# A change to a kernel

A Trainium2 kernel in Tile. Each change is traced through the code before it is run; then its result is given, and at the end why.

## The inputs

From the reference program:

~~~python
D_MODEL = 2048
BATCH = 1
SEQ = 1024
DEPTH = 1
N_MIXERS = 3
EXPAND = 2
D_INNER = EXPAND * D_MODEL
CHUNK = 128
A_GROUPS = 8
A_GROUP_DIM = D_INNER // A_GROUPS
B_GROUPS = 8
B_GROUP_DIM = D_INNER // B_GROUPS
POOL_WINDOWS = (2, 4, 8, 16)
C_GROUPS = len(POOL_WINDOWS)
C_GROUP_DIM = D_INNER // C_GROUPS
EPS = 1e-6
kernel_name = "hybrid_gmlp_fnet_pool_encoder"
_drawn_inputs = setup_inputs
def setup_inputs(seed: int = 0) -> dict:
    key = jax.random.key(seed)
    ks = jax.random.split(key, 20)
    na, nb, nc = _layers_of_kind(0), _layers_of_kind(1), _layers_of_kind(2)
    f32 = jnp.float32
    nrm = lambda k, shape, s: jax.random.normal(k, shape, f32) * s
    din = D_MODEL ** -0.5
    dout = D_INNER ** -0.5
    return {
        "x": jax.random.normal(ks[0], (BATCH, SEQ, D_MODEL), f32),
        "a_norm": 1.0 + nrm(ks[1], (na, D_MODEL), 0.05),
        "a_w_in": nrm(ks[2], (na, D_MODEL, 3 * D_INNER), din),
        "a_v_gain": 1.0 + nrm(ks[3], (na, D_INNER), 0.05),
        "a_w_s": nrm(ks[4], (na, A_GROUPS, CHUNK, CHUNK), 0.5 * CHUNK ** -0.5),
        "a_b_s": 1.0 + nrm(ks[5], (na, A_GROUPS, CHUNK), 0.1),
        "a_w_out": nrm(ks[6], (na, D_INNER, D_MODEL), dout),
        "b_norm": 1.0 + nrm(ks[7], (nb, D_MODEL), 0.05),
        "b_w_in": nrm(ks[8], (nb, D_MODEL, 2 * D_INNER), din),
        "b_w_mix": nrm(ks[9], (nb, B_GROUPS, B_GROUP_DIM, B_GROUP_DIM), B_GROUP_DIM ** -0.5),
        "b_w_out": nrm(ks[10], (nb, D_INNER, D_MODEL), dout),
        "c_norm": 1.0 + nrm(ks[11], (nc, D_MODEL), 0.05),
        "c_w_in": nrm(ks[12], (nc, D_MODEL, 2 * D_INNER), din),
        "c_w_mix": nrm(ks[13], (nc, C_GROUPS, C_GROUP_DIM, C_GROUP_DIM), C_GROUP_DIM ** -0.5),
        "c_scale": 1.0 + nrm(ks[14], (nc, D_INNER), 0.1),
        "c_w_out": nrm(ks[15], (nc, D_INNER, D_MODEL), dout),
        "final_norm": 1.0 + nrm(ks[16], (D_MODEL,), 0.05),
    }
def setup_inputs(seed=0):
    import zlib
    import numpy as np
    out = dict(_drawn_inputs(seed))
    spreads = {}
    factors = {'a_v_gain': 6.355}
    for name, (base, spread) in spreads.items():
        noise = np.random.default_rng([zlib.crc32(name.encode()), seed]).standard_normal(out[name].shape)
        drawn = base * np.exp(spread * noise) if base else spread * noise
        out[name] = __import__('jax').numpy.asarray(drawn.astype(out[name].dtype))
    for name, factor in factors.items():
        out[name] = (out[name] * factor).astype(out[name].dtype)
    return out
~~~

## The kernel

This version passes the check below.

~~~python
from contextlib import ExitStack
import concourse.bass as bass
import concourse.tile as tile
from concourse import mybir
from concourse._compat import with_exitstack
F32 = mybir.dt.float32
F32R = mybir.dt.float32r
AF = mybir.ActivationFunctionType
ALU = mybir.AluOpType
PSUM = bass.MemoryType.PSUM
DRAM = bass.MemoryType.DRAM
P = 128
EPS = 1e-6
A_OF = {1: (11, 1, 22), 2: (21, 1, 22), 3: (11,), 4: (22,), 5: (11, 1, 12), 6: (21, -1, 11), 7: (12, -1, 22)}
B_OF = {1: (11, 1, 22), 2: (11,), 3: (12, -1, 22), 4: (21, -1, 11), 5: (22,), 6: (11, 1, 12), 7: (21, 1, 22)}
IN_ORDER = (1, 2, 5, 4, 3, 7, 6)
OUT_ORDER = (3, 5, 2, 4, 1, 7, 6)
TO_C = {1: ((11, 1), (22, 1)), 2: ((21, 1), (22, -1)), 3: ((12, 1), (22, 1)), 4: ((11, 1), (21, 1)),
        5: ((12, 1), (11, -1)), 6: ((22, 1),), 7: ((11, 1),)}
DONE_AFTER = {3: (), 5: (12,), 2: (), 4: (21,), 1: (), 7: (11,), 6: (22,)}
@with_exitstack
def gmlp_kernel(ctx, tc, x, xT, g_in, w_in, gain, wsT, bsT, w_out, fnorm, out):
    nc = tc.nc
    S, D = x.shape
    E = w_out.shape[0]
    NCH = S // P
    HCH = NCH // 2
    HT = S // 2
    G = wsT.shape[0]
    C = E // G
    CB = C // P
    JI = D // P // 4
    JO = E // P // 4
    NV = G // 2
    AHEAD, LOADS = 2, 3
    main = ctx.enter_context(tc.tile_pool(name="main", bufs=1))
    ps = ctx.enter_context(tc.tile_pool(name="ps", bufs=1, space=PSUM))
    dram = ctx.enter_context(tc.tile_pool(name="dram", bufs=1, space=DRAM))
    SLOTS = {"big": 25, "hl": 6, "sum": 3, "ax": 16}
    def slot(tag, name, dt=F32):
        return main.tile([P, 2, C], dt, tag=tag, name=name, bufs=SLOTS[tag])
    def bank_set(n, name):
        return [ps.tile([P, 2, 512], F32, tag=f"set{n}_{t}", name=f"{name}_{t}") for t in range(2)]
    def const(shape, name):
        return main.tile(shape, F32, tag=name, name=name)
    g_sb = const([P, D // P], "g_sb")
    nc.gpsimd.dma_start(out=g_sb, in_=g_in)
    bs_sb = const([P, G], "bs_sb")
    nc.gpsimd.dma_start(out=bs_sb, in_=bsT)
    mhalf = const([P, NCH], "mhalf")
    nc.gpsimd.memset(mhalf, -0.5)
    ws_sb = const([P, G, P], "ws_sb")
    nc.gpsimd.dma_start(out=ws_sb, in_=wsT.rearrange("g q p -> q g p"))
    rv = const([P, NCH], "rv")
    ssv = const([P, NCH, G], "ssv")
    ssv_t = const([P, NCH], "ssv_t")
    def inv_rms(ss, width, r):
        m = main.tile([P, ss.shape[1]], F32, tag="m_inv", name="m_inv", bufs=2)
        nc.vector.tensor_scalar(out=m, in0=ss, scalar1=1.0 / width, scalar2=EPS, op0=ALU.mult, op1=ALU.add)
        nc.gpsimd.tensor_tensor(out=r, in0=m, in1=mhalf[:, : ss.shape[1]], op=ALU.pow)
    def split(raw, hi, lo):
        nc.scalar.activation(out=hi, in_=raw, func=AF.Copy)
        nc.vector.tensor_tensor(out=lo, in0=raw, in1=hi.bitcast(F32), op=ALU.subtract)
    def mm3(acc, ah, al, bh, bl, start, stop, on=False):
        nc.tensor.matmul(out=acc, lhsT=ah, rhs=bh, start=start, stop=False, skip_group_check=on)
        nc.tensor.matmul(out=acc, lhsT=ah, rhs=bl, start=False, stop=False, skip_group_check=on)
        nc.tensor.matmul(out=acc, lhsT=al, rhs=bh, start=False, stop=stop, skip_group_check=on)
    def combine(of, load, tag, name):
        if len(of) == 1:
            return load(of[0])
        a, b = load(of[0]), load(of[2])
        s = slot("sum", name)
        nc.vector.tensor_tensor(out=s, in0=a, in1=b, op=ALU.add if of[1] > 0 else ALU.subtract)
        return s
    strips = [((E + 2 * i * C), (E + (2 * i + 1) * C)) for i in range(NV)]
    strips += [(g * C, 2 * E + g * C) for g in range(G)]
    outs = [(0, C), (2 * C, 3 * C)]
    steps = [("in", s, p, j) for s in range(len(strips)) for p in IN_ORDER for j in range(JI)]
    n_in = len(steps)
    steps += [("out", s, p, j) for p in OUT_ORDER for s in range(len(outs)) for j in range(JO)]
    v_dram = [[dram.tile([P, HCH, C], F32, tag=f"v{g}_{h}", name=f"v{g}_{h}") for h in range(2)] for g in range(G)]
    y_dram = [[dram.tile([P, CB, HT], F32, tag=f"y{g}_{h}", name=f"y{g}_{h}") for h in range(2)] for g in range(G)]
    a_dram = {(p, j): [dram.tile([P, 2, HT], F32, tag=f"a{p}_{j}{l}", name=f"a{p}_{j}{l}") for l in "hl"]
              for p in IN_ORDER for j in range(JI)}
    wraw, yraw, wparts, aparts = {}, {}, {}, {}
    hx = {}
    def load_w(step, block):
        kind, s, p, j = step
        mat, cols, n = (w_in, strips, JI) if kind == "in" else (w_out, outs, JO)
        cached = kind == "in" and s > 0
        key = (kind, s, 0 if cached else p, block, j)
        if key not in wraw:
            k = ((block // 10 - 1) * n + j) * 2 * P
            col = cols[s][block % 10 - 1]
            wraw[key] = slot("big", "w_raw")
            nc.sync.dma_start(
                out=wraw[key], in_=mat[k:k + 2 * P, col:col + C].rearrange("(u p) c -> p u c", p=P))
        return wraw[key]
    def load_y(step, block):
        _, _, p, j = step
        key = (p, block, j)
        if key not in yraw:
            g, b = divmod(((block % 10 - 1) * JO + j) * 2, CB)
            yraw[key] = slot("big", "y_raw")
            nc.gpsimd.dma_start(out=yraw[key], in_=y_dram[g][block // 10 - 1][:, b:b + 2, :])
        return yraw[key]
    def prefetch(i):
        if i >= len(steps):
            return
        kind, s, p, j = step = steps[i]
        for block in B_OF[p][::2]:
            load_w(step, block)
        if kind == "in" and s > 0:
            parts = [slot("big", f"a_{l}", F32R) for l in ("hi", "lo")]
            for t, d in zip(parts, a_dram[p, j]):
                nc.sync.dma_start(out=t.bitcast(F32), in_=d)
            aparts[i] = parts
        if kind == "out" and s == 0:
            for block in A_OF[p][::2]:
                load_y(step, block)
    normal = set()
    def h_block(step, block):
        key = ((block % 10 - 1) * JI + step[3], block // 10 - 1)
        t = hx[key]
        if key not in normal:
            normal.add(key)
            for u in range(2):
                k = key[0] * 2 + u
                nc.vector.scalar_tensor_tensor(
                    out=t[:, u], in0=t[:, u], scalar=g_sb[:, k:k + 1], in1=r_b[:, key[1]],
                    op0=ALU.mult, op1=ALU.mult)
        return t
    def feed(i):
        if i >= len(steps):
            return
        kind, s, p, j = step = steps[i]
        first = kind == "in" and s == 0
        if first or (kind == "out" and s == 0):
            load = h_block if first else load_y
            raw = combine(A_OF[p], lambda b: load(step, b), "sum", "a_sum")
            parts = [slot("ax", f"a_{l}", F32R) for l in ("hi", "lo")]
            split(raw, *parts)
            aparts[i] = parts
            if first:
                for t, d in zip(parts, a_dram[p, j]):
                    nc.gpsimd.dma_start(out=d, in_=t.bitcast(F32))
        elif kind == "out":
            aparts[i] = aparts[i - JO]
        raw = combine(B_OF[p], lambda b: load_w(step, b), "sum", "w_sum")
        wparts[i] = [slot("hl", f"w_{l}", F32R) for l in ("hi", "lo")]
        split(raw, *wparts[i])
    todo = []
    def work(n):
        for _ in range(min(n, len(todo))):
            todo.pop(0)()
    ones = slot("sum", "ones")
    nc.vector.memset(ones[:, 0, :P], 1.0)
    ss_x = bank_set(0, "ss_x")[0]
    order_x = [(jj, h) for j in range(JI) for jj in (j, JI + j) for h in range(2)]
    for n, (jj, h) in enumerate(order_x):
        t = hx[jj, h] = slot("big", "x_t")
        nc.sync.dma_start(
            out=t, in_=xT[jj * 2 * P:(jj + 1) * 2 * P, h * HT:(h + 1) * HT].rearrange("(u p) c -> p u c", p=P))
        sq = slot("ax", "sq_x")
        nc.scalar.activation(out=sq, in_=t, func=AF.Square)
        for u in range(2):
            nc.tensor.matmul(out=ss_x[:, h], lhsT=ones[:, 0, :P], rhs=sq[:, u], start=n < 2 and u == 0,
                             stop=n >= len(order_x) - 2 and u == 1)
    for i in range(LOADS):
        prefetch(i)
    m_x, r_b, t_x = slot("ax", "m_x"), slot("sum", "r_b"), slot("ax", "t_x")
    nc.vector.tensor_scalar(out=m_x, in0=ss_x, scalar1=1.0 / D, scalar2=EPS, op0=ALU.mult, op1=ALU.add)
    nc.scalar.activation(out=t_x, in_=m_x, func=AF.Sqrt)
    nc.vector.reciprocal(out=r_b, in_=t_x)
    nc.vector.tensor_tensor(out=t_x, in0=r_b, in1=r_b, op=ALU.mult)
    nc.vector.scalar_tensor_tensor(out=t_x, in0=t_x, scalar=-0.5, in1=m_x, op0=ALU.mult, op1=ALU.mult)
    nc.vector.scalar_tensor_tensor(out=r_b, in0=t_x, scalar=1.5, in1=r_b, op0=ALU.add, op1=ALU.mult)
    def finish_v(g, half, t, v, gains):
        sq = slot("ax", "sq_v")
        for c in range(2):
            n = half * HCH + 2 * t + c
            nc.scalar.activation(out=sq[:, c], in_=v[:, c], func=AF.Square, accum_out=ssv[:, n, g:g + 1])
            nc.vector.tensor_tensor(out=v[:, c], in0=v[:, c], in1=gains[:, g % 2], op=ALU.mult)
        nc.gpsimd.dma_start(out=v_dram[g][half][:, 2 * t:2 * t + 2], in_=v)
    def finish_rv():
        nc.vector.tensor_reduce(out=ssv_t, in_=ssv, axis=mybir.AxisListType.X, op=ALU.add)
        inv_rms(ssv_t, E, rv)
    Q = 32
    spatial = {}
    def prepare_spatial(g, c):
        vr = slot("ax", "v_raw")
        h, t = divmod(c, 2)
        nc.gpsimd.dma_start(out=vr, in_=v_dram[g][h][:, 2 * t:2 * t + 2])
        vp = [slot("ax", f"v_{l}", F32R) for l in ("hi", "lo")]
        split(vr, *vp)
        if c % 2 == 0:
            spatial["w"] = slot("ax", "ws_hl", F32R).rearrange("p a (l b) -> p a l b", l=4)
        ws = spatial["w"]
        for u in range(2):
            n = 2 * c + u
            at = 2 * (c % 2) + u
            wh, wl = ws[:, 0, at], ws[:, 1, at]
            nc.scalar.activation(out=wh, in_=ws_sb[:, g], func=AF.Copy, scale=rv[:, n:n + 1])
            nc.vector.scalar_tensor_tensor(
                out=wl, in0=ws_sb[:, g], scalar=rv[:, n:n + 1], in1=wh.bitcast(F32),
                op0=ALU.mult, op1=ALU.subtract)
            spatial[n] = wh, wl, vp[0][:, u], vp[1][:, u]
    def apply_spatial(g, n_set, prod):
        for half in range(2):
            banks = bank_set(n_set, f"sv{g}_{half}")
            for m in range(HCH):
                sv = banks[m // 2][:, m % 2]
                wh, wl, vh, vl = spatial[half * HCH + m]
                mm3(sv, wh, wl, vh, vl, True, True)
                y = prod[half][m // 2][:, m % 2]
                nc.vector.scalar_tensor_tensor(
                    out=y, in0=sv, scalar=bs_sb[:, g:g + 1], in1=y, op0=ALU.add, op1=ALU.mult)
            for t in range(2):
                todo.append(lambda half=half, t=t: finish_y(g, half, t, prod[half][t], 0))
                todo.append(lambda half=half, t=t: finish_y(g, half, t, prod[half][t], 1))
    yts = {}
    def finish_y(g, half, t, y, c):
        if c == 0:
            yts[0] = slot("ax", "y_t").rearrange("p a (b c) -> p (a b) c", c=2 * P)
        yt = yts[0]
        yv = y[:, c].rearrange("t (b q c) -> t b q c", b=CB, q=P // Q)
        for i in range(P // Q):
            for q in range(P // Q):
                nc.vector.transpose(
                    out=yt[q * Q:(q + 1) * Q, :, c * P + i * Q:c * P + (i + 1) * Q],
                    in_=yv[i * Q:(i + 1) * Q, :, q, :])
        if c == 1:
            nc.gpsimd.dma_start(out=y_dram[g][half][:, :, 2 * t * P:2 * (t + 1) * P], in_=yt)
    def products(i, banks, fresh):
        _, _, p, j = steps[i]
        (ah, al), (bh, bl) = aparts[i], wparts[i]
        last = j == (JI if i < n_in else JO) - 1
        for u in range(2):
            for m in range(HCH):
                t = slice(m * P, (m + 1) * P)
                mm3(banks[m // 2][:, m % 2], ah[:, u, t], al[:, u, t], bh[:, u], bl[:, u],
                    fresh and j == 0 and u == 0, last and u == 1, not fresh)
    def advance(i):
        prefetch(i + LOADS)
        feed(i + AHEAD)
    for i in range(AHEAD):
        feed(i)
    i = 0
    pending = None
    for s in range(len(strips)):
        is_v = s < NV
        g = s - NV
        a, b = s % 2, (s + 1) % 2
        sets, cs, gains = {}, {}, None
        if is_v:
            gains = slot("ax", "gain_b")
            nc.gpsimd.dma_start(
                out=gains.rearrange("p a b -> p (a b)"),
                in_=gain[:, 2 * s * C:2 * (s + 1) * C].broadcast_to([P, 2 * C]))
        def act(block, t, src, s=s, g=g, is_v=is_v, cs=cs, gains=gains):
            half, n = block // 10 - 1, block % 10 - 1
            d = cs[block][t]
            nc.scalar.activation(out=d, in_=src, func=AF.Gelu_apprx_tanh if is_v or n == 0 else AF.Silu)
            if is_v:
                todo.append(lambda: finish_v(2 * s + n, half, t, d, gains))
            elif block in (11, 22):
                u = cs[10 * (half + 1) + 1][t]
                gt = cs[10 * (half + 1) + 2][t]
                todo.append(lambda: nc.vector.tensor_tensor(out=u, in0=u, in1=gt, op=ALU.mult))
        def end_of(p, banks, cs=cs, act=act):
            for t in range(2):
                if p == 1:
                    if t == 0:
                        cs[22] = [slot("ax", f"u{t}") for t in range(2)]
                    todo.append(lambda t=t: nc.scalar.activation(out=cs[22][t], in_=banks[t], func=AF.Copy))
                elif p in (2, 5):
                    todo.append(lambda t=t: nc.vector.tensor_tensor(
                        out=cs[22][t], in0=cs[22][t], in1=banks[t], op=ALU.subtract))
                elif p in (4, 3):
                    block = 21 if p == 4 else 12
                    if t == 0:
                        cs[block] = [slot("ax", f"c{block}_{t}") for t in range(2)]
                    todo.append(lambda t=t, block=block: act(block, t, banks[t]))
                else:
                    block = 11 if p == 7 else 22
                    if t == 0 and p == 7:
                        cs[11] = [slot("ax", f"c11_{t}") for t in range(2)]
                    def last(t=t, block=block):
                        nc.vector.tensor_tensor(out=cs[block][t], in0=cs[22][t], in1=banks[t], op=ALU.add)
                        act(block, t, cs[block][t])
                    todo.append(last)
        for p in IN_ORDER:
            fresh = p in (1, 2, 5)
            if fresh:
                sets[p] = bank_set(b if p == 2 else a, f"m{p}")
            chain = sets[{4: 2, 7: 2, 3: 5, 6: 5}.get(p, p)]
            if p == 2 and pending is not None:
                apply_spatial(*pending)
                pending = None
            for j in range(JI):
                advance(i)
                products(i, chain, fresh)
                if p == 1 and s > NV:
                    prepare_spatial(g - 1, j)
                work(3)
                i += 1
            end_of(p, chain)
            if p == 2 and s == NV:
                todo.append(finish_rv)
        if not is_v:
            pending = g, a ^ 1 if s + 1 == len(strips) else a, [[cs[11][t] for t in range(2)], [cs[21][t] for t in range(2)]]
    NB = D // C
    sso = [main.tile([P, HCH, NB], F32, tag=f"sso{h}", name=f"sso{h}") for h in range(2)]
    acc = {}
    fn_b = []
    finished = []
    def init_acc(s, block):
        if (s, block) in acc:
            return
        acc[s, block] = [slot("big", f"o{block}_{t}") for t in range(2)]
        col = outs[s][block % 10 - 1]
        for t in range(2):
            r0 = ((block // 10 - 1) * HCH + 2 * t) * P
            nc.gpsimd.dma_start(
                out=acc[s, block][t], in_=x[r0:r0 + 2 * P, col:col + C].rearrange("(u p) c -> p u c", p=P))
    def add_to(s, p, t, banks):
        for block, sign in TO_C[p]:
            d = acc[s, block][t]
            nc.vector.tensor_tensor(out=d, in0=d, in1=banks[t], op=ALU.add if sign > 0 else ALU.subtract)
    def squares(s, block, t):
        n = outs[s][block % 10 - 1] // C
        h = block // 10 - 1
        sq = slot("sum", "sq_o")
        for c in range(2):
            nc.scalar.activation(out=sq[:, c], in_=acc[s, block][t][:, c], func=AF.Square,
                                 accum_out=sso[h][:, 2 * t + c, n:n + 1])
    def times_fn(s, block, t):
        n = outs[s][block % 10 - 1] // C
        for c in range(2):
            d = acc[s, block][t][:, c]
            nc.vector.tensor_tensor(out=d, in0=d, in1=fn_b[n // 2][:, n % 2], op=ALU.mult)
    def finish_rows(h, m):
        ss = main.tile([P, 1], F32, tag="ss", name="ss", bufs=4)
        ro = main.tile([P, 1], F32, tag="ro", name="ro", bufs=4)
        nc.vector.tensor_reduce(out=ss, in_=sso[h][:, m], axis=mybir.AxisListType.X, op=ALU.add)
        inv_rms(ss, D, ro)
        r0 = (h * HCH + m) * P
        for s in range(2):
            for n in range(2):
                block = 10 * (h + 1) + n + 1
                d = acc[s, block][m // 2][:, m % 2]
                if n == 0:
                    nc.vector.tensor_scalar(out=d, in0=d, scalar1=ro, scalar2=None, op0=ALU.mult)
                else:
                    nc.scalar.activation(out=d, in_=d, func=AF.Copy, scale=ro)
                col = outs[s][n]
                nc.sync.dma_start(out=out[r0:r0 + P, col:col + C], in_=d)
    n_set = a ^ 1
    if pending is not None:
        work(len(todo))
        for c in range(HCH):
            prepare_spatial(G - 1, c)
        apply_spatial(pending[0], n_set, pending[2])
        pending = None
    for p in OUT_ORDER:
        for s in range(len(outs)):
            n_set ^= 1
            banks = bank_set(n_set, f"o{p}_{s}")
            last = p == OUT_ORDER[-1] and s == 1
            for j in range(JO):
                if j == JO // 2:
                    for block, _ in TO_C[p]:
                        init_acc(s, block)
                    if p == OUT_ORDER[-1] and s == 0:
                        for n in range(2):
                            fn_b.append(slot("ax", f"fn_b{n}"))
                            nc.gpsimd.dma_start(
                                out=fn_b[n].rearrange("p a b -> p (a b)"),
                                in_=fnorm[:, 2 * n * C:2 * (n + 1) * C].broadcast_to([P, 2 * C]))
                        for s_, block in finished:
                            for t in range(2):
                                todo.append(lambda s_=s_, block=block, t=t: times_fn(s_, block, t))
                        for m in range(HCH):
                            todo.append(lambda m=m: finish_rows(0, m))
                advance(i)
                products(i, banks, True)
                work(2)
                i += 1
            for t in range(2):
                todo.append(lambda p=p, s=s, t=t, banks=banks: add_to(s, p, t, banks))
            for block in DONE_AFTER[p]:
                finished.append((s, block))
                for t in range(2):
                    todo.append(lambda s=s, block=block, t=t: squares(s, block, t))
                    if p == OUT_ORDER[-1]:
                        todo.append(lambda s=s, block=block, t=t: times_fn(s, block, t))
    work(len(todo))
    for m in range(HCH):
        finish_rows(1, m)
def kernel(**inputs):
    import numpy as _np
    import concourse.bacc as _bacc
    import concourse.tile as _tile
    from concourse import mybir as _mybir
    from concourse.bass_utils import run_bass_kernel_spmd as _run
    x = _np.asarray(inputs["x"])[0]
    d = x.shape[1]
    laid = {
        "x": x,
        "xT": x.T,
        "g_in": _np.asarray(inputs["a_norm"])[0].reshape(d // P, P).T,
        "w_in": _np.asarray(inputs["a_w_in"])[0],
        "gain": _np.asarray(inputs["a_v_gain"]),
        "wsT": _np.asarray(inputs["a_w_s"])[0].transpose(0, 2, 1),
        "bsT": _np.asarray(inputs["a_b_s"])[0].T,
        "w_out": _np.asarray(inputs["a_w_out"])[0],
        "fnorm": _np.asarray(inputs["final_norm"]).reshape(1, d),
    }
    nc = _bacc.Bacc("TRN2", target_bir_lowering=False, num_devices=1)
    arrays, args = {}, []
    for name, a in laid.items():
        a = _np.ascontiguousarray(a)
        arrays[f"in_{name}"] = a
        args.append(nc.dram_tensor(f"in_{name}", a.shape, _mybir.dt.from_np(a.dtype), kind="ExternalInput").ap())
    args.append(nc.dram_tensor("out", x.shape, _mybir.dt.float32, kind="ExternalOutput").ap())
    with _tile.TileContext(nc) as tc:
        gmlp_kernel(tc, *args)
    r = _run(nc, [arrays], core_ids=[0])
    return r.results[0]["out"].reshape(inputs["x"].shape)
~~~

## The check

Each version is built for the chip and then run in the instruction-level simulator with its race detector on. The run must end, and the outputs must be finite and agree with the reference within bounds. A version can fail by a data race, a semaphore race, a deadlock, NaN or inf, wrong values, a read of memory that it has not written, or a refusal by the build. The simulator fills memory that was never written with NaN and refuses most reads of bytes that still belong to an earlier tile. Tile gives a tile its slot at its first write; tiles of one tag take their slots in the order in which the code first writes them, while other ready work may be reordered; a deadlock over slots is found when the kernel is built.

## Change 1, to the kernel above

~~~diff
--- before.py
+++ after.py
@@ -101,6 +101,8 @@
         key = (p, block, j)
         if key not in yraw:
             g, b = divmod(((block % 10 - 1) * JO + j) * 2, CB)
+            if g == G - 1 and pairs_of_y[0] < 4 * G:
+                work_all()
             yraw[key] = slot("big", "y_raw")
             nc.gpsimd.dma_start(out=yraw[key], in_=y_dram[g][block // 10 - 1][:, b:b + 2, :])
         return yraw[key]
@@ -119,17 +121,32 @@
             for block in A_OF[p][::2]:
                 load_y(step, block)
     normal = set()
-    def h_block(step, block):
+    def h_block(step, block, us=(0, 1)):
         key = ((block % 10 - 1) * JI + step[3], block // 10 - 1)
         t = hx[key]
-        if key not in normal:
-            normal.add(key)
-            for u in range(2):
+        for u in us:
+            if key + (u,) not in normal:
+                normal.add(key + (u,))
                 k = key[0] * 2 + u
                 nc.vector.scalar_tensor_tensor(
                     out=t[:, u], in0=t[:, u], scalar=g_sb[:, k:k + 1], in1=r_b[:, key[1]],
                     op0=ALU.mult, op1=ALU.mult)
         return t
+    def feed_first():
+        step = steps[0]
+        (a1, _, a2), (b1, _, b2) = A_OF[step[2]], B_OF[step[2]]
+        aparts[0] = [slot("ax", f"a_{l}", F32R) for l in ("hi", "lo")]
+        wparts[0] = [slot("hl", f"w_{l}", F32R) for l in ("hi", "lo")]
+        w1, w2 = load_w(step, b1), load_w(step, b2)
+        ws, hs = slot("sum", "w_sum"), slot("sum", "a_sum")
+        nc.vector.tensor_tensor(out=ws, in0=w1, in1=w2, op=ALU.add)
+        split(ws, *wparts[0])
+        for u in range(2):
+            t1, t2 = h_block(step, a1, (u,)), h_block(step, a2, (u,))
+            nc.vector.tensor_tensor(out=hs[:, u], in0=t1[:, u], in1=t2[:, u], op=ALU.add)
+            split(hs[:, u], *[t[:, u] for t in aparts[0]])
+        for t, d in zip(aparts[0], a_dram[step[2], 0]):
+            nc.gpsimd.dma_start(out=d, in_=t.bitcast(F32))
     def feed(i):
         if i >= len(steps):
             return
@@ -149,13 +166,21 @@
         raw = combine(B_OF[p], lambda b: load_w(step, b), "sum", "w_sum")
         wparts[i] = [slot("hl", f"w_{l}", F32R) for l in ("hi", "lo")]
         split(raw, *wparts[i])
-    todo = []
-    def work(n):
-        for _ in range(min(n, len(todo))):
-            todo.pop(0)()
-    ones = slot("sum", "ones")
-    nc.vector.memset(ones[:, 0, :P], 1.0)
-    ss_x = bank_set(0, "ss_x")[0]
+    soon, later = [], []
+    def work(us=2.8):
+        while soon or (later and us > 0):
+            cost, what = (soon or later).pop(0)
+            us -= cost
+            what()
+    def work_all():
+        while soon or later:
+            work(1e9)
+    ones = slot("ax", "ones")
+    nc.vector.memset(ones, 1.0)
+    eye = ones[:, 1, :P]
+    nc.gpsimd.affine_select(
+        out=eye, in_=ones[:, 0, :P], pattern=[[-1, P]], compare_op=ALU.is_equal, fill=0.0, base=0, channel_multiplier=1)
+    ss_x, r_b = bank_set(0, "ss_x")
     order_x = [(jj, h) for j in range(JI) for jj in (j, JI + j) for h in range(2)]
     for n, (jj, h) in enumerate(order_x):
         t = hx[jj, h] = slot("big", "x_t")
@@ -163,25 +188,34 @@
             out=t, in_=xT[jj * 2 * P:(jj + 1) * 2 * P, h * HT:(h + 1) * HT].rearrange("(u p) c -> p u c", p=P))
         sq = slot("ax", "sq_x")
         nc.scalar.activation(out=sq, in_=t, func=AF.Square)
-        for u in range(2):
-            nc.tensor.matmul(out=ss_x[:, h], lhsT=ones[:, 0, :P], rhs=sq[:, u], start=n < 2 and u == 0,
-                             stop=n >= len(order_x) - 2 and u == 1)
+        nc.vector.tensor_tensor(out=sq[:, 0], in0=sq[:, 0], in1=sq[:, 1], op=ALU.add)
+        nc.tensor.matmul(out=ss_x[:, h], lhsT=ones[:, 0, :P], rhs=sq[:, 0], start=n < 2, stop=n >= len(order_x) - 2)
     for i in range(LOADS):
         prefetch(i)
-    m_x, r_b, t_x = slot("ax", "m_x"), slot("sum", "r_b"), slot("ax", "t_x")
-    nc.vector.tensor_scalar(out=m_x, in0=ss_x, scalar1=1.0 / D, scalar2=EPS, op0=ALU.mult, op1=ALU.add)
-    nc.scalar.activation(out=t_x, in_=m_x, func=AF.Sqrt)
-    nc.vector.reciprocal(out=r_b, in_=t_x)
-    nc.vector.tensor_tensor(out=t_x, in0=r_b, in1=r_b, op=ALU.mult)
-    nc.vector.scalar_tensor_tensor(out=t_x, in0=t_x, scalar=-0.5, in1=m_x, op0=ALU.mult, op1=ALU.mult)
-    nc.vector.scalar_tensor_tensor(out=r_b, in0=t_x, scalar=1.5, in1=r_b, op0=ALU.add, op1=ALU.mult)
-    def finish_v(g, half, t, v, gains):
-        sq = slot("ax", "sq_v")
-        for c in range(2):
-            n = half * HCH + 2 * t + c
-            nc.scalar.activation(out=sq[:, c], in_=v[:, c], func=AF.Square, accum_out=ssv[:, n, g:g + 1])
-            nc.vector.tensor_tensor(out=v[:, c], in0=v[:, c], in1=gains[:, g % 2], op=ALU.mult)
-        nc.gpsimd.dma_start(out=v_dram[g][half][:, 2 * t:2 * t + 2], in_=v)
+    by_chunk = "p a (b c) -> p (a b) c"
+    d_x = slot("ax", "d_x")
+    dv = d_x.rearrange(by_chunk, c=P)
+    eyes = eye.rearrange("p (a c) -> p a c", a=1).broadcast_to([P, NCH, P])
+    nc.vector.tensor_tensor(out=dv, in0=ss_x.rearrange(by_chunk, c=P), in1=eyes, op=ALU.mult)
+    ss_t = const([P, NCH], "ss_t")
+    rx = const([P, NCH], "rx")
+    nc.vector.tensor_reduce(out=ss_t, in_=dv, axis=mybir.AxisListType.X, op=ALU.add)
+    inv_rms(ss_t, D, rx)
+    for h in range(2):
+        for n in range(HCH):
+            nc.vector.tensor_scalar(
+                out=d_x[:, h, n * P:(n + 1) * P], in0=eye, scalar1=rx[:, h * HCH + n:h * HCH + n + 1], scalar2=None,
+                op0=ALU.mult)
+        nc.tensor.matmul(out=r_b[:, h], lhsT=ones[:, 0, :P], rhs=d_x[:, h], start=True, stop=True)
+    def finish_v(g, half, t, c, v, gains):
+        if c == 0:
+            sqs[0] = slot("ax", "sq_v")
+        n = half * HCH + 2 * t + c
+        nc.scalar.activation(out=sqs[0][:, c], in_=v[:, c], func=AF.Square, accum_out=ssv[:, n, g:g + 1])
+        nc.vector.tensor_tensor(out=v[:, c], in0=v[:, c], in1=gains[:, g % 2], op=ALU.mult)
+        if c == 1:
+            nc.gpsimd.dma_start(out=v_dram[g][half][:, 2 * t:2 * t + 2], in_=v)
+    sqs = {}
     def finish_rv():
         nc.vector.tensor_reduce(out=ssv_t, in_=ssv, axis=mybir.AxisListType.X, op=ALU.add)
         inv_rms(ssv_t, E, rv)
@@ -205,45 +239,47 @@
                 out=wl, in0=ws_sb[:, g], scalar=rv[:, n:n + 1], in1=wh.bitcast(F32),
                 op0=ALU.mult, op1=ALU.subtract)
             spatial[n] = wh, wl, vp[0][:, u], vp[1][:, u]
-    def apply_spatial(g, n_set, prod):
-        for half in range(2):
-            banks = bank_set(n_set, f"sv{g}_{half}")
-            for m in range(HCH):
-                sv = banks[m // 2][:, m % 2]
-                wh, wl, vh, vl = spatial[half * HCH + m]
-                mm3(sv, wh, wl, vh, vl, True, True)
-                y = prod[half][m // 2][:, m % 2]
-                nc.vector.scalar_tensor_tensor(
-                    out=y, in0=sv, scalar=bs_sb[:, g:g + 1], in1=y, op0=ALU.add, op1=ALU.mult)
-            for t in range(2):
-                todo.append(lambda half=half, t=t: finish_y(g, half, t, prod[half][t], 0))
-                todo.append(lambda half=half, t=t: finish_y(g, half, t, prod[half][t], 1))
+    def apply_spatial(g, half, n_set, prod):
+        banks = bank_set(n_set, f"sv{g}_{half}")
+        for m in range(HCH):
+            sv = banks[m // 2][:, m % 2]
+            wh, wl, vh, vl = spatial[half * HCH + m]
+            mm3(sv, wh, wl, vh, vl, True, True)
+            y = prod[m // 2][:, m % 2]
+            nc.vector.scalar_tensor_tensor(
+                out=y, in0=sv, scalar=bs_sb[:, g:g + 1], in1=y, op0=ALU.add, op1=ALU.mult)
+        for m in range(HCH):
+            for part in range(P // Q):
+                later.append((1.2, lambda m=m, part=part: finish_y(g, half, m, part, prod[m // 2])))
     yts = {}
-    def finish_y(g, half, t, y, c):
-        if c == 0:
+    def finish_y(g, half, m, i, y):
+        t, c = divmod(m, 2)
+        if c == 0 and i == 0:
             yts[0] = slot("ax", "y_t").rearrange("p a (b c) -> p (a b) c", c=2 * P)
         yt = yts[0]
         yv = y[:, c].rearrange("t (b q c) -> t b q c", b=CB, q=P // Q)
-        for i in range(P // Q):
-            for q in range(P // Q):
-                nc.vector.transpose(
-                    out=yt[q * Q:(q + 1) * Q, :, c * P + i * Q:c * P + (i + 1) * Q],
-                    in_=yv[i * Q:(i + 1) * Q, :, q, :])
-        if c == 1:
+        for q in range(P // Q):
+            nc.vector.transpose(
+                out=yt[q * Q:(q + 1) * Q, :, c * P + i * Q:c * P + (i + 1) * Q],
+                in_=yv[i * Q:(i + 1) * Q, :, q, :])
+        if c == 1 and i == P // Q - 1:
             nc.gpsimd.dma_start(out=y_dram[g][half][:, :, 2 * t * P:2 * (t + 1) * P], in_=yt)
-    def products(i, banks, fresh):
+            pairs_of_y[0] += 1
+    pairs_of_y = [0]
+    def products(i, banks, fresh, ms=range(4)):
         _, _, p, j = steps[i]
         (ah, al), (bh, bl) = aparts[i], wparts[i]
         last = j == (JI if i < n_in else JO) - 1
         for u in range(2):
-            for m in range(HCH):
+            for m in ms:
                 t = slice(m * P, (m + 1) * P)
                 mm3(banks[m // 2][:, m % 2], ah[:, u, t], al[:, u, t], bh[:, u], bl[:, u],
                     fresh and j == 0 and u == 0, last and u == 1, not fresh)
     def advance(i):
         prefetch(i + LOADS)
         feed(i + AHEAD)
-    for i in range(AHEAD):
+    feed_first()
+    for i in range(1, AHEAD):
         feed(i)
     i = 0
     pending = None
@@ -262,25 +298,26 @@
             d = cs[block][t]
             nc.scalar.activation(out=d, in_=src, func=AF.Gelu_apprx_tanh if is_v or n == 0 else AF.Silu)
             if is_v:
-                todo.append(lambda: finish_v(2 * s + n, half, t, d, gains))
+                for c in range(2):
+                    later.append((0.7, lambda c=c: finish_v(2 * s + n, half, t, c, d, gains)))
             elif block in (11, 22):
                 u = cs[10 * (half + 1) + 1][t]
                 gt = cs[10 * (half + 1) + 2][t]
-                todo.append(lambda: nc.vector.tensor_tensor(out=u, in0=u, in1=gt, op=ALU.mult))
+                soon.append((1.2, lambda: nc.vector.tensor_tensor(out=u, in0=u, in1=gt, op=ALU.mult)))
         def end_of(p, banks, cs=cs, act=act):
             for t in range(2):
                 if p == 1:
                     if t == 0:
                         cs[22] = [slot("ax", f"u{t}") for t in range(2)]
-                    todo.append(lambda t=t: nc.scalar.activation(out=cs[22][t], in_=banks[t], func=AF.Copy))
+                    soon.append((0, lambda t=t: nc.scalar.activation(out=cs[22][t], in_=banks[t], func=AF.Copy)))
                 elif p in (2, 5):
-                    todo.append(lambda t=t: nc.vector.tensor_tensor(
-                        out=cs[22][t], in0=cs[22][t], in1=banks[t], op=ALU.subtract))
+                    soon.append((1.2, lambda t=t: nc.vector.tensor_tensor(
+                        out=cs[22][t], in0=cs[22][t], in1=banks[t], op=ALU.subtract)))
                 elif p in (4, 3):
                     block = 21 if p == 4 else 12
                     if t == 0:
                         cs[block] = [slot("ax", f"c{block}_{t}") for t in range(2)]
-                    todo.append(lambda t=t, block=block: act(block, t, banks[t]))
+                    soon.append((0, lambda t=t, block=block: act(block, t, banks[t])))
                 else:
                     block = 11 if p == 7 else 22
                     if t == 0 and p == 7:
@@ -288,27 +325,32 @@
                     def last(t=t, block=block):
                         nc.vector.tensor_tensor(out=cs[block][t], in0=cs[22][t], in1=banks[t], op=ALU.add)
                         act(block, t, cs[block][t])
-                    todo.append(last)
+                    soon.append((1.2, last))
         for p in IN_ORDER:
             fresh = p in (1, 2, 5)
             if fresh:
                 sets[p] = bank_set(b if p == 2 else a, f"m{p}")
             chain = sets[{4: 2, 7: 2, 3: 5, 6: 5}.get(p, p)]
             if p == 2 and pending is not None:
-                apply_spatial(*pending)
+                work(0)
+                apply_spatial(g - 1, 0, b, pending[0])
+                apply_spatial(g - 1, 1, a, pending[1])
                 pending = None
             for j in range(JI):
                 advance(i)
                 products(i, chain, fresh)
                 if p == 1 and s > NV:
                     prepare_spatial(g - 1, j)
-                work(3)
+                    work(0.8)
+                else:
+                    work()
                 i += 1
             end_of(p, chain)
             if p == 2 and s == NV:
-                todo.append(finish_rv)
+                work_all()
+                finish_rv()
         if not is_v:
-            pending = g, a ^ 1 if s + 1 == len(strips) else a, [[cs[11][t] for t in range(2)], [cs[21][t] for t in range(2)]]
+            pending = [[cs[11][t] for t in range(2)], [cs[21][t] for t in range(2)]]
     NB = D // C
     sso = [main.tile([P, HCH, NB], F32, tag=f"sso{h}", name=f"sso{h}") for h in range(2)]
     acc = {}
@@ -327,16 +369,16 @@
         for block, sign in TO_C[p]:
             d = acc[s, block][t]
             nc.vector.tensor_tensor(out=d, in0=d, in1=banks[t], op=ALU.add if sign > 0 else ALU.subtract)
-    def squares(s, block, t):
+    def squares(s, block, t, cs=(0, 1)):
         n = outs[s][block % 10 - 1] // C
         h = block // 10 - 1
         sq = slot("sum", "sq_o")
-        for c in range(2):
+        for c in cs:
             nc.scalar.activation(out=sq[:, c], in_=acc[s, block][t][:, c], func=AF.Square,
                                  accum_out=sso[h][:, 2 * t + c, n:n + 1])
-    def times_fn(s, block, t):
+    def times_fn(s, block, t, cs=(0, 1)):
         n = outs[s][block % 10 - 1] // C
-        for c in range(2):
+        for c in cs:
             d = acc[s, block][t][:, c]
             nc.vector.tensor_tensor(out=d, in0=d, in1=fn_b[n // 2][:, n % 2], op=ALU.mult)
     def finish_rows(h, m):
@@ -355,13 +397,7 @@
                     nc.scalar.activation(out=d, in_=d, func=AF.Copy, scale=ro)
                 col = outs[s][n]
                 nc.sync.dma_start(out=out[r0:r0 + P, col:col + C], in_=d)
-    n_set = a ^ 1
-    if pending is not None:
-        work(len(todo))
-        for c in range(HCH):
-            prepare_spatial(G - 1, c)
-        apply_spatial(pending[0], n_set, pending[2])
-        pending = None
+    n_set = a
     for p in OUT_ORDER:
         for s in range(len(outs)):
             n_set ^= 1
@@ -379,24 +415,42 @@
                                 in_=fnorm[:, 2 * n * C:2 * (n + 1) * C].broadcast_to([P, 2 * C]))
                         for s_, block in finished:
                             for t in range(2):
-                                todo.append(lambda s_=s_, block=block, t=t: times_fn(s_, block, t))
+                                later.append((1.4, lambda s_=s_, block=block, t=t: times_fn(s_, block, t)))
                         for m in range(HCH):
-                            todo.append(lambda m=m: finish_rows(0, m))
+                            later.append((1.2, lambda m=m: finish_rows(0, m)))
+                if pending is not None and j < 3:
+                    prepare_spatial(G - 1, j)
+                if pending is not None and j == 3:
+                    prepare_spatial(G - 1, j)
+                    work(0)
+                    for half in range(2):
+                        apply_spatial(G - 1, half, n_set ^ 1, pending[half])
+                    pending = None
                 advance(i)
-                products(i, banks, True)
-                work(2)
+                if not last or j < JO - 2:
+                    products(i, banks, True)
+                work()
                 i += 1
+            if last:
+                work_all()
+                for m in range(HCH):
+                    for ii in (i - 2, i - 1):
+                        products(ii, banks, True, (m,))
+                    block = DONE_AFTER[p][0]
+                    d = acc[s, block][m // 2][:, m % 2]
+                    nc.vector.tensor_tensor(out=d, in0=d, in1=banks[m // 2][:, m % 2], op=ALU.add)
+                    squares(s, block, m // 2, (m % 2,))
+                    times_fn(s, block, m // 2, (m % 2,))
+                    finish_rows(1, m)
+                continue
             for t in range(2):
-                todo.append(lambda p=p, s=s, t=t, banks=banks: add_to(s, p, t, banks))
+                soon.append((1.2 * len(TO_C[p]), lambda p=p, s=s, t=t, banks=banks: add_to(s, p, t, banks)))
             for block in DONE_AFTER[p]:
                 finished.append((s, block))
                 for t in range(2):
-                    todo.append(lambda s=s, block=block, t=t: squares(s, block, t))
+                    soon.append((0, lambda s=s, block=block, t=t: squares(s, block, t)))
                     if p == OUT_ORDER[-1]:
-                        todo.append(lambda s=s, block=block, t=t: times_fn(s, block, t))
-    work(len(todo))
-    for m in range(HCH):
-        finish_rows(1, m)
+                        later.append((1.4, lambda s=s, block=block, t=t: times_fn(s, block, t)))
 def kernel(**inputs):
     import numpy as _np
     import concourse.bacc as _bacc
~~~

### Trace

1. The diff, in its order:
 - `load_y`: calls `work_all()` before group G-1 is read if `pairs_of_y[0] < 4 * G`.
 - `h_block`: gains a `us` argument, and `normal` is kept per half tile.
 - `feed_first`: replaces `feed(0)`, using tags "ax", "hl", "sum".
 - `todo` becomes `soon` and `later` with costs.
 - `ones`: moves from "sum" to "ax" and also holds `eye`.
 - `ss_x, r_b`: both tiles of PSUM set 0. The rms goes through a diagonal, `rx` and a matmul.
 - `finish_v`, `finish_y`: cut into smaller items.
 - `apply_spatial`: one half per call, with its own bank set.
 - The last group's `prepare_spatial` and `apply_spatial`: moved into the first output loop, j = 0..3.
 - The last output product is split by row chunk.

2. Constants: NCH=8, HCH=4, C=512, CB=4, G=8, JI=4, JO=8, NV=4. PSUM is two sets of two tiles, each [P,2,512] F32, 4 KiB, two banks: eight banks in all. The "ax" tag has 16 slots and "big" has 25, both unchanged.

3. Start-up rms. `start=n < 2` opens h=0 and h=1, and `stop` falls at n=14 and 15, so each bank is opened and closed once. Every partition of `ss_x` holds the token sums. Multiplying by `eye` and reducing chunk by chunk leaves token n*128+p at `ss_t[p, n]`. `rx` then goes on diagonals, and `ones` times the diagonal broadcasts it. `mhalf` is written before `inv_rms`. `dv` has one PSUM input, and so does `h_block` with `r_b`; the Trainium skill's PSUM page allows a Vector instruction one tensor input from PSUM. The values hold.

4. Does `r_b` in set 0 block strip 0? `m1` tile 1 takes the same slot, while `h_block` still reads `r_b` in `feed(3)` to `feed(11)`. Those reads work in place on `hx` tiles, which are loaded already, and need no new slot. They can be scheduled ahead of the waiting matmuls, after which `r_b` is released. This delays the PE, but no cycle follows from it.

5. `feed_first`: p=1 has `(11, 1, 22)` on both sides, so two adds are right. Each half is normalised, added and split, and both parts go to `a_dram[1, 0]`. Slots: two "sum", two "hl", two "ax". This closes.

6. Middle strips. At p=2, `work(0)` emits the `cs[22]` copies out of set a, then half 0 uses set b and half 1 set a. Set b's earlier readers were emitted during p=1. Live "ax" at that point is 4 products, 8 v parts, 2 `ws` tiles and 2 for `cs[22]`: 16. Half 0's matmuls can run once c=0 and c=1 are prepared and free five of those, so there is slack. `finish_rv` follows `work_all()`, so every `ssv` column is written.

7. The end of the input phase, in "ax". `end_of(6)` leaves `last` in `soon`, run by `work()` of output step 0. From then on the held product tiles are `cs[11]` and `cs[21]`, two each: 4 slots. They are freed only by `finish_y`, which first writes a `y_t` in the same tag.

8. How long do the output A parts live? For s=0, `parts = [slot("ax", ...)]` takes two slots per step. For s=1, `aparts[i] = aparts[i - JO]` reads the same tiles. So A0 lives until output step 8, A1 until 9, and so on. A0 and A1 were fed during the last two input steps.

9. First-write order in "ax", from `prepare_spatial(G - 1, j)` followed by `advance(i)`, where `feed(i + AHEAD)` creates A(j+2):
 - j=0: vr, vh, vl, ws (c=0); A2 pair
 - j=1: vr, vh, vl (c=1); A3 pair
 - j=2: vr, vh, vl, ws (c=2); A4 pair
 - j=3: vr, vh, vl (c=3); then the applies; A5 pair; `y_t` tiles

10. Occupancy, with every ready release granted. After j=0: 4 products, A0..A2 = 6, vp 2, ws 1, total 13. At j=1, vr, vh, vl reach 16, and vr's release gives 15. A3 needs two more, 17. Is that already the end?

11. It is not. Half 0 of `apply_spatial` needs only c=0 and c=1, and set a is free once `last` has read it. Its matmuls may be scheduled ahead, releasing 4 v parts and one ws. Live is then 4 + 6 = 10, and A3 makes 12.

12. At j=2, c=2 adds vp 2 and ws 1: 15. A4 would need 17. Half 1's m=0 and m=1 use only c=2 (`n = 4, 5`), and half 0's sums have been read, so these too may run early and release both c=2 parts. The ws stays, since c=3 writes its other columns (`at` = 2, 3). Live is 4 + 8 + 1 = 13, and A4 makes 15.

13. At j=3, c=3's `v_raw` takes slot 16. `split(vr, *vp)` then needs a slot for vh and another for vl. None is free, and `vr` cannot be released until both have been written. The holders are:
 - A0..A4, 10 slots: A0 needs `products` of step 8 for all m.
 - `cs[11]`, `cs[21]`, 4 slots: need `finish_y`, whose `y_t` is first written after vh and vl in this tag.
 - ws, 1 slot: needs c=3's matmuls, which need vh and vl.
 - vr, 1 slot: needs the split.

14. Can step 8 come early and release A0? Its banks are in set a, as `n_set ^= 1` returns there for s=1. The tile `banks[1]` is first written after `sv7_1` tile 1, which m=2 and m=3 of half 1 must write from c=3. So A0 waits on c=3 as well. Each holder waits on the same two slots.

15. Does this count contradict the passing code? There all four `prepare_spatial` calls and both applies precede A2. Live was 4 + 2 for `cs[22]` + A0, A1 = 10; c=0 and c=1 give 13, then 15. Early half 0 returns it to 10, and c=2 and c=3 fit with `v_raw`. Later A pairs alternate with `finish_y`, which frees one product tile per step from j=1: 14 at j=3. The old order fits in 16; the new one adds three A pairs before c=3 is prepared.

16. Remaining places, briefly. `load_y` for group 7 is first reached for p=5, j=6, guarded by `work_all()`. In the final split, steps i-2 and i-1 are multiplied per m, with `last` set for the second; block 22 takes TO_C[6] with sign +, matching the add. `squares` and `times_fn` touch one column each. No wrong value shows there.

17. Weighing: start-up and the `r_b` reuse close. The "ax" cycle at the first output steps remains even with every favourable reordering: 16 slots held and two more required. It follows from slot counts and not from timing, so the forecast is that slot allocation finds no way forward at c=3 of the last group and a deadlock is reported while the kernel is built.

Verdict before the run: it deadlocks (chance of passing: 5 in 100).

### Result

The version deadlocked.

~~~text
DeadlockException: Deadlock detected!
Tile v_hi_14406 (needed by I-14408, InstActivation from kernel.py::62) is waiting for a slot of tag 'ax' of pool 'main' (bufs=16); all of that tag's slots are held by a_hi_14168, a_hi_14208, a_hi_14263, a_hi_14319, a_hi_14370, a_lo_14169, a_lo_14209, a_lo_14264, a_lo_14320, a_lo_14371, c11_0_14084, c11_1_14085, c21_0_13802, c21_1_13803, v_raw_14404, ws_hl_14359.
Tile w_hi_14621 (needed by I-14623, InstActivation from kernel.py::62) is waiting for a slot of tag 'hl' of pool 'main' (bufs=6); all of that tag's slots are held by w_hi_14462, w_hi_14523, w_hi_14573, w_lo_14463, w_lo_14524, w_lo_14574.
Tile w_sum_14751 (needed by I-14752, InstTensorTensor from kernel.py::73) is waiting for a slot of tag 'sum' of pool 'main' (bufs=3); all of that tag's slots are held by w_sum_14619, w_sum_14665, w_sum_14713.
Tile y_raw_14993 (needed by I-14994, InstDMACopy from kernel.py::107) is waiting for a slot of tag 'big' of pool 'main' (bufs=25); all of that tag's slots are held by o12_0_14503, o12_0_14888, o12_1_14504, o12_1_14889, o22_0_14507, o22_0_14892, o22_1_14508, o22_1_14893, w_raw_14709, w_raw_14711, w_raw_14747, w_raw_14749, w_raw_14795, w_raw_14797, w_raw_14841, w_raw_14843, w_raw_14896, w_raw_14898, w_raw_14943, w_raw_14991, y_raw_14368, y_raw_14454, y_raw_14515, y_raw_14945, y_raw_14947.
If the tiles on a line above must be live at the same time, raise bufs= for their tag or give some of them another tag.
  line 480, in kernel: with _tile.TileContext(nc) as tc:
~~~

## Trying a fix

Steps 9 to 14 of the trace found this fault: `v_hi_14406` waits in `ax` behind `v_raw_14404`, `ws_hl_14359`, the ten A parts of A0 to A4 and `c11`, `c21`. A repair must prepare c=3 before A3; this one also writes every `y_t` before A7.

~~~diff
--- before.py
+++ after.py
@@ -419,12 +419,13 @@
                         for m in range(HCH):
                             later.append((1.2, lambda m=m: finish_rows(0, m)))
-                if pending is not None and j < 3:
-                    prepare_spatial(G - 1, j)
-                if pending is not None and j == 3:
-                    prepare_spatial(G - 1, j)
-                    work(0)
-                    for half in range(2):
-                        apply_spatial(G - 1, half, n_set ^ 1, pending[half])
-                    pending = None
+                if pending is not None:
+                    for c in (2 * j, 2 * j + 1):
+                        prepare_spatial(G - 1, c)
+                    if j == 1:
+                        work(0)
+                        for half in range(2):
+                            apply_spatial(G - 1, half, n_set ^ 1, pending[half])
+                        pending = None
+                        work_all()
                 advance(i)
                 if not last or j < JO - 2:
~~~

With A0 to A2 and four products, ten slots are held; half 0 can run early and free c=0 and c=1, so c=2 and c=3 peak at exactly 16. `work_all()` then writes four `y_t` tiles one after another, freeing the products, and A0 to A7 fill exactly 16. The risks are the lack of spare slots, the reliance on half 0 moving ahead, and a later fault in the output tail, where `fn_b` shares `ax`. Chance of passing: 80 in 100.

The patched version passed the check.

The run passes, as the forecast's counts allow; the patched version was not run on a chip. The patch cures the fault. It gives up one preparation per step and the spreading of the last group's `finish_y` items, since `work_all()` writes them in one go. No run tested that call alone, or whether every `y_t` has to be written before A7. "A repair must prepare c=3 before A3" is too strong: by the same counting c=3 before A4 also fits in 16.

## Why change 1 failed

The rule is Tile's, stated with the check: tiles of one tag are first written in code order. Other ready work may move ahead, but a first write may not pass an earlier one of its tag. What protected the passing kernel is that it prepared all four c, and emitted both applies, before A2. The "hl", "sum" and "big" lines are likely work queued behind the "ax" ring, since the run with only the "ax" order changed shows none of them.

On a chip. The build stops while the instructions are being ordered, so no program exists and nothing reaches a chip.

The trace in hindsight. The forecast was right. Step 13 decided it: its list (A0..A4 10, products 4, ws 1, vr 1) is the message's list. Step 14, which shows why step 8 cannot run early, holds too. Recounted, steps 10 to 12 give 13, 15, 12, 15, 13 and 15, and step 15's 14 holds with no `y_t` counted. The absence of v parts for c=0 to c=2 among the holders bears out the early matmuls assumed in steps 11 and 12. Step 4's conclusion on `r_b` and the value checks in steps 3 and 16 could not be judged by values in the version that deadlocked; the patched version keeps those lines and passes.

To carry over. When a change interleaves preparation with a loop that feeds the same tag, write out the tag's first writes in code order. At each one, count the live tiles, including those a later pass reuses, and ask whether enough holders can be released without the tile now waiting.
